# A change to a kernel

A Trainium2 kernel in Tile. Each change is traced through the code before it is run; then its result is given, and at the end why.

## The inputs

From the reference program:

~~~python
D_MODEL = 1024
BATCH = 1
SEQ = 512
DEPTH = 1
CTX_LEN = 256
GRID_W = 64
N_SUB = 3
N_MOD = 3 * N_SUB
FFN_HIDDEN = 2816
GLA_HEADS = 4
GLA_DK = 128
GLA_DV = 256
GLA_KEY = GLA_HEADS * GLA_DK
GLA_VAL = GLA_HEADS * GLA_DV
GLA_RANK = 16
GLA_TAU = 16.0
GLA_CHUNK = 64
LRU_WIDTH = 1024
LRU_BLOCKS = 8
LRU_BW = LRU_WIDTH // LRU_BLOCKS
LRU_C = 8.0
CONV_K = 4
EPS = 1e-6
IN_SIZES = (GLA_KEY, GLA_KEY, GLA_VAL, GLA_VAL, GLA_RANK, GLA_RANK,
            LRU_WIDTH, LRU_WIDTH, D_MODEL, D_MODEL)
IN_WIDTH = 2 * GLA_KEY + 2 * GLA_VAL + 2 * GLA_RANK + 2 * LRU_WIDTH + 2 * D_MODEL
kernel_name = "hybrid_gla_rglru_macaron_prefix_block"
_drawn_inputs = setup_inputs
def setup_inputs(seed: int = 0) -> dict:
    key = jax.random.key(seed)
    ks = jax.random.split(key, 32)
    nrm = jax.random.normal
    D = D_MODEL
    p = (jax.random.uniform(ks[25], (DEPTH, 2, LRU_WIDTH), minval=0.9, maxval=0.999)) ** (1.0 / LRU_C)
    return {
        "x": nrm(ks[0], (BATCH, SEQ, D)),
        "c": nrm(ks[1], (BATCH, D)),
        "ctx": nrm(ks[2], (BATCH, CTX_LEN, D)),
        "c_ctx": nrm(ks[3], (D,)),
        "w_ada": nrm(ks[4], (DEPTH, D, N_MOD * D)) * (0.5 * D ** -0.5),
        "b_ada": nrm(ks[5], (DEPTH, N_MOD * D)) * 0.02,
        "norm_w": 1.0 + 0.05 * nrm(ks[6], (DEPTH, N_SUB, D)),
        "ffn1_wi": nrm(ks[7], (DEPTH, D, 2 * FFN_HIDDEN)) * D ** -0.5,
        "ffn1_wo": nrm(ks[8], (DEPTH, FFN_HIDDEN, D)) * FFN_HIDDEN ** -0.5,
        "ffn2_wi": nrm(ks[9], (DEPTH, D, 2 * FFN_HIDDEN)) * D ** -0.5,
        "ffn2_wo": nrm(ks[10], (DEPTH, FFN_HIDDEN, D)) * FFN_HIDDEN ** -0.5,
        "w_in": nrm(ks[11], (DEPTH, D, IN_WIDTH)) * D ** -0.5,
        "gla_fup": nrm(ks[12], (DEPTH, 2, GLA_RANK, GLA_KEY)) * GLA_RANK ** -0.5,
        "gla_fb": nrm(ks[13], (DEPTH, 2, GLA_KEY)) * 0.1,
        "gla_norm_w": 1.0 + 0.05 * nrm(ks[14], (DEPTH, GLA_DV)),
        "conv_w": nrm(ks[15], (DEPTH, CONV_K, LRU_WIDTH)) * CONV_K ** -0.5,
        "conv_b": nrm(ks[16], (DEPTH, LRU_WIDTH)) * 0.02,
        "lru_wr": nrm(ks[17], (DEPTH, 2, LRU_BLOCKS, LRU_BW, LRU_BW)) * LRU_BW ** -0.5,
        "lru_br": nrm(ks[18], (DEPTH, 2, LRU_WIDTH)) * 0.02,
        "lru_wi": nrm(ks[19], (DEPTH, 2, LRU_BLOCKS, LRU_BW, LRU_BW)) * LRU_BW ** -0.5,
        "lru_bi": nrm(ks[20], (DEPTH, 2, LRU_WIDTH)) * 0.02,
        "lru_lam": jnp.log(p) - jnp.log1p(-p),
        "w_out_gla": nrm(ks[21], (DEPTH, GLA_VAL, D)) * GLA_VAL ** -0.5,
        "w_out_lru": nrm(ks[22], (DEPTH, LRU_WIDTH, D)) * LRU_WIDTH ** -0.5,
        "w_o": nrm(ks[23], (DEPTH, D, D)) * D ** -0.5,
        "final_norm_w": 1.0 + 0.05 * nrm(ks[24], (D,)),
    }
def setup_inputs(seed=0):
    import zlib
    import numpy as np
    out = dict(_drawn_inputs(seed))
    spreads = {}
    factors = {'gla_fup': 3.137,
     'gla_fb': 8.0,
     'gla_norm_w': 8.0,
     'lru_br': 64.0,
     'lru_bi': 37.34,
     'conv_b': 3.064}
    for name, (base, spread) in spreads.items():
        noise = np.random.default_rng([zlib.crc32(name.encode()), seed]).standard_normal(out[name].shape)
        drawn = base * np.exp(spread * noise) if base else spread * noise
        out[name] = __import__('jax').numpy.asarray(drawn.astype(out[name].dtype))
    for name, factor in factors.items():
        out[name] = (out[name] * factor).astype(out[name].dtype)
    return out
~~~

## The kernel

This version passes the check below. Parts that the changes do not touch are left out, as marked.

~~~python
from contextlib import ExitStack, contextmanager
from itertools import chain, cycle
import concourse.bass as bass
import concourse.tile as tile
from concourse import mybir
from concourse.masks import make_identity
from concourse._compat import with_exitstack
F32 = mybir.dt.float32
F32R = mybir.dt.float32r
I32 = mybir.dt.int32
AF = mybir.ActivationFunctionType
ALU = mybir.AluOpType
# ... lines 13 to 15 left out
P = 128
D = 1024
KT = D // P
SEQ = 512
CTX = 256
TOK = SEQ + CTX
# ... lines 22 to 26 left out
CH = 64
TAU = 16.0
EPS = 1e-6
O_Q, O_K, O_V, O_G, O_FD, O_XL, O_YL, O_GA, O_GB = 0, 512, 1024, 2048, 3072, 3104, 4128, 5152, 6176
class Block:
# ... lines 32 to 36 left out
        self.banks = ctx.enter_context(ExitStack())
# ... lines 38 to 41 left out
    def n(self, s):
        self.uid += 1
        return f"{s}_{self.uid}"
    def psum(self, pairs):
        self.banks.close()
        self.pairs = pairs
        pool = lambda n: self.banks.enter_context(self.tc.tile_pool(name=self.n("ps"), bufs=n, space=PSUM, reuse_waits="tile"))
# ... lines 49 to 54 left out
        return self.pss.tile([P, 512], F32, tag="sm", name=self.n("sm"))
    def split(self, hi, lo, src, eng=None):
        nc = self.nc
        if eng == "v":
            nc.vector.tensor_copy(hi, src)
        else:
            nc.scalar.copy(hi, src)
        rest = lambda: (nc.gpsimd if eng == "p" else nc.vector).tensor_tensor(out=lo, in0=src, in1=hi.bitcast(F32), op=ALU.subtract)
        if self.rests is None:
            rest()
        else:
            self.rests.append(rest)
    def rest(self, n=1):
        for _ in range(n):
            self.rests.pop(0)()
    @contextmanager
    def in_order(self):
# ... lines 72 to 78 stand in the diff
                if e in last:
                    self.tc.add_manual_dep(i, last[e], mybir.DependencyInfo(mybir.DependencyClass.NoSync, mybir.DependencyReason.DATA),
                                           reason="in_order")
                last[e] = i.name
    def load_raw(self, parts, kts):
        out = []
        for k in range(0, kts, 4):
            n = min(4, kts - k)
            pool, bufs = next(self.raw_pools)
            raw = pool.tile([P, 4, 256], F32, tag="raw", name=self.n("raw"), bufs=bufs)
            at = 0
            for w, r0, c0, w_cols in parts:
                src = w[r0 + k * P : r0 + (k + n) * P, c0 : c0 + w_cols].rearrange("(kt p) n -> p kt n", p=P)
                self.nc.sync.dma_start(out=raw[:, :n, at : at + w_cols], in_=src)
                at += w_cols
            out.append(raw)
        return out
    def ring(self):
        pool, bufs = next(self.piece_pools)
        t = lambda k: pool.tile([P, 512], F32R, tag="w" + k, name=self.n("w" + k), bufs=bufs)
        return t("h"), t("l")
    def load_w(self, parts, kts=KT, room=None):
        raw = self.load_raw(parts, kts)
        width = sum(p[3] for p in parts)
        out = []
        for k in range(0, kts, 2):
            h, l = (t.rearrange("p (k n) -> p k n", k=2) for t in (room or self.ring)())
            self.split(h[:, :, :width], l[:, :, :width], raw[k // 4][:, k % 4 : k % 4 + 2, :width])
            out.append((h, l))
        return out
    def stream(self, items):
        self.items = list(items)
        self.nitem = 0
        self.pending, self.live, self.rings = [], [], []
        self.held = 0
# ... lines 114 to 119 stand in the diff
        self.piece_pools, self.raw_pools = (cycle([(r[0], r[k]) for r in self.rings for _ in range(r[k])]) for k in (1, 2))
    def fetch(self, more=0):
        if self.budget is not None:
            self.budget += more
        while self.nitem < len(self.items) and self.budget != 0:
            n, make = self.items[self.nitem]
            if n == 0:
                if not self.held:
                    return
                self.held -= 1
            elif n > self.room:
                return
            self.nitem += 1
            if self.budget is not None:
                self.budget -= 1
            self.room -= n
            self.pending.append((n, make()))
    def next_w(self):
        self.fetch()
        n, w = self.pending.pop(0)
        self.live.append(n)
        return w
    def done_w(self):
        self.room += self.live.pop(0)
# ... lines 144 to 153 stand in the diff
            h, l = (t.rearrange("p (k n) -> p k n", k=2) for t in self.ring())
            self.split(h, l, raw[:, i % 2 * 2 : i % 2 * 2 + 2, :])
            return h, l
        return [(1, lambda i=i: make(i)) for i in range(4)], load
    def tile_item(self, parts, kts=KT):
        return ((kts + 1) // 2, lambda: self.load_w(parts, kts))
    def kept_item(self, parts):
        def room():
            return tuple(self.kept.tile([P, 512], F32R, tag="k" + k, name=self.n("k" + k), bufs=8) for k in "hl")
        return (0, lambda: self.load_w(parts, room=room))
    def hold(self):
        self.held += 1
        self.fetch()
    def gemm(self, jobs, segs, kts=KT, order=None, shared=False):
        nc = self.nc
        for kt in order or range(kts):
            for n, (ps, w, c0, cols) in enumerate(jobs):
                for i in range(3):
                    wk = w[kt // 2][i // 2][:, kt % 2, c0 : c0 + cols]
                    for s0, width, x in segs:
                        xs = x(kt)[(0, 1, 0)[i]]
# ... lines 175 to 180 left out
                        if shared and kt == 0 and i == 0:
                            if n:
                                self.after(ins, first)
                            first = ins
# ... lines 185 to 188 left out
            t = self.sp.tile([P, 4, P], F32, tag="ws", name=self.n("ws"), bufs=self.sums)
# ... lines 190 to 203 left out
    def half_operands(self, u):
        o = lambda k, t: lambda kt: u(k, t, kt)
        v = lambda j: lambda kt: self.T[j][kt]
        self.hx = [o(0, 0), o(1, 0), v(2), o(1, 1), v(1), v(3), v(0)]
    def half_sums(self, kt, x0, x1, last=None):
        nc, T = self.nc, self.T
        V = nc.vector
        def less(out, x, b, y):
            if b is None:
                V.tensor_tensor(out=out, in0=x, in1=y, op=ALU.subtract)
            else:
                V.scalar_tensor_tensor(out=out, in0=x, scalar=b, in1=y, op0=ALU.add, op1=ALU.subtract)
        (a, ab), (c, cb) = x1
        less(a, a, ab, x0[0])
        less(c, c, cb, a)
        less(x0[0], c, None, x0[0])
        self.split(*T[2][kt], x0[0])
        self.split(*T[1][kt], c)
        (last or V).tensor_tensor(out=c, in0=x0[1], in1=c, op=ALU.subtract)
        return a, c
    def half_gemm(self, N, out, fill):
        nc = self.nc
        banks = []
# ... lines 227 to 263 left out
    def both(self):
        return [self.useg(0), self.useg(1)]
# ... lines 266 to 270 left out
    def columns(self, g, parts):
# ... lines 272 to 274 left out
        rows = g.tile([n, P], F32, name=f"rows_{name}")
        cols = self.const.tile([P, n], F32, name=f"cols_{name}")
        at, out = 0, {}
# ... lines 278 to 281 left out
        def turn():
            ps = self.small()
            nc.tensor.transpose(ps[:, :n], rows, self.ident[:n, :n])
            nc.vector.tensor_copy(cols, ps[:, :n])
        return out, turn
    def setup(self):
# ... lines 288 to 292 left out
        v, turn = self.columns(self.tmp, (
# ... lines 294 to 315 left out
    def setup_rest(self):
        a = self.a
        v, turn = self.columns(self.tmp, (
# ... lines 319 to 336 left out
    def lru_scales(self):
        nc, c = self.nc, self.const
        V = nc.vector
# ... lines 340 to 345 left out
        V.tensor_scalar(out=g, in0=self.lam, scalar1=-1.0, scalar2=None, op0=ALU.mult)
        V.tensor_tensor(out=y, in0=self.lam, in1=g, op=ALU.max)
        V.tensor_scalar(out=y, in0=y, scalar1=100.0, scalar2=None, op0=ALU.min)
# ... lines 349 to 356 left out
        N = 9
        V.tensor_scalar(out=f, in0=y, scalar1=(-1.0) ** N / math.factorial(N), scalar2=None, op0=ALU.mult)
        for j in range(N - 1, 0, -1):
            V.scalar_tensor_tensor(out=f, in0=f, scalar=(-1.0) ** j / math.factorial(j), in1=y, op0=ALU.add, op1=ALU.mult)
        V.scalar_tensor_tensor(out=e, in0=f, scalar=1.0, in1=e, op0=ALU.add, op1=ALU.mult)
        V.tensor_scalar(out=m, in0=e, scalar1=2.0, scalar2=None, op0=ALU.add)
        V.reciprocal(out=m, in_=m)
        V.tensor_tensor(out=m, in0=m, in1=e, op=ALU.mult)
        V.tensor_tensor(out=y, in0=m, in1=m, op=ALU.mult)
        V.tensor_scalar(out=f, in0=y, scalar1=1.0 / 19, scalar2=None, op0=ALU.mult)
        for j in range(17, 2, -2):
            V.scalar_tensor_tensor(out=f, in0=f, scalar=1.0 / j, in1=y, op0=ALU.add, op1=ALU.mult)
        V.scalar_tensor_tensor(out=f, in0=f, scalar=1.0, in1=m, op0=ALU.add, op1=ALU.mult)
        V.tensor_scalar(out=g, in0=g, scalar1=0.0, scalar2=None, op0=ALU.max)
        V.scalar_tensor_tensor(out=g, in0=f, scalar=2.0, in1=g, op0=ALU.mult, op1=ALU.add)
        V.tensor_scalar(out=self.s1, in0=g, scalar1=-8.0, scalar2=None, op0=ALU.mult)
        V.tensor_scalar(out=self.s2, in0=g, scalar1=-16.0, scalar2=None, op0=ALU.mult)
        V.tensor_scalar(out=self.s1n, in0=g, scalar1=8.0, scalar2=None, op0=ALU.mult)
    def ada_parts(self, raw, k):
        t = [self.ap.tile([P, 4, 256], F32R, tag="aw" + j, name=self.n("aw" + j), bufs=3) for j in "hl"]
        self.split(*t, raw[:, 4 * k : 4 * k + 4, :])
        return t
    def ada_first(self, w):
# ... lines 380 to 383 left out
        for kt in range(KT):
            if whole:
                nc.tensor.matmul(ps[:2, :256], self.cs[:, kt, :], w[:, kt, :], start=kt == 0, stop=kt == KT - 1)
            else:
                for i in range(2):
                    nc.tensor.matmul(ps[:4, :256], self.cs4[:, kt, :], w[kt // 4][i][:, kt % 4, :],
                                     start=kt == 0 and i == 0, stop=kt == KT - 1 and i == 1)
# ... lines 391 to 397 stand in the diff
        nc = self.nc
        ps = self.small()
        for j in range(2):
            dst, r = ps[:, 2 * j : 2 * j + 2], rows[:, j * P : (j + 1) * P]
            if rows.shape[0] == 2:
# ... lines 403 to 412 left out
    def ada_load(self, chunk, t, k, bufs=2):
        raw = self.tmp.tile([P, 2, 256], F32, tag="apiece", name=self.n("apiece"), bufs=bufs)
        c0 = chunk * D + t * 256
        self.nc.sync.dma_start(out=raw, in_=self.a["w_ada"][0][k * 256 : (k + 1) * 256, c0 : c0 + 256].rearrange("(kt p) n -> p kt n", p=P))
        return raw
    def ada_mul(self, raw, acc, ns, k):
        nc = self.nc
        for kt in range(2):
# ... lines 421 to 428 left out
    def ada_raw(self, c, t):
        raw = self.ap.tile([P, KT, 256], F32, tag="araw", name=self.n("araw"), bufs=3)
# ... lines 431 to 433 left out
    def ada_gate(self):
        nc, g = self.nc, self.tmp
        raws, parts, cols = [], [], None
        for n in range(18):
            if 0 < n < 17:
# ... lines 439 to 448 left out
                if k == 3:
                    rows = g.tile([4, 256], F32, tag="arow", name=self.n("arow"), bufs=1)
# ... lines 451 to 478 left out
        row = g.tile([4, SEQ], F32, tag="ar", name=self.n("ar"), bufs=1)[:1, :w]
# ... lines 480 to 492 left out
    def ada_rest(self, jobs, extra=None, bufs=2):
# ... lines 494 to 496 left out
        rows = g.tile([32, P], F32, tag="rows", name=self.n("rows"), bufs=1)[:n]
        pieces = [(c, t, k) for c, t in jobs for k in range(4)]
        raws, todo = [], []
# ... lines 500 to 517 left out
        turn = self.setup_rest() if extra else None
# ... lines 519 to 528 left out
        for _ in range(5 if late else 2):
# ... lines 530 to 548 left out
    def sq_acc(self, kt, s, t0=0, w=None):
# ... lines 550 to 572 left out
        self.turn = ins
    def after(self, ins, first):
        self.tc.add_manual_dep(ins.ins, first.ins.name,
# ... lines 576 to 589 left out
        for kt in range(KT):
# ... lines 591 to 595 left out
    def modulate_tile(self, i, s, kt, t0, w, R, x=None):
# ... lines 597 to 603 left out
        if kt in ((2, 5, 7) if i == 2 else ()) and x is None:
# ... lines 605 to 610 left out
        self.high = nc.scalar.activation(hi, t, AF.Identity, bias=b)
        self.mark = nc.vector.scalar_tensor_tensor(out=lo, in0=t, scalar=b, in1=hi.bitcast(F32), op0=ALU.add, op1=ALU.subtract)
        return b
    def begin(self, left, side, token_pool, sums_pool, sums):
        nc, a, g = self.nc, self.a, self.tmp
        V = nc.vector
        self.setup()
        xin = []
        def load(xp, t):
            xin.append(xp.tile([P, D], F32, name=f"xin{t}"))
            nc.sync.dma_start(out=xin[t], in_=a[("x", "ctx")[t // 4]][0][t % 4 * P : (t % 4 + 1) * P, :])
        raw, part, rows, cols = {}, {}, {}, {}
        ss, m, r = (g.tile([P, 8], F32, name="s" + k) for k in "smr")
        R = g.tile([P, TOK], F32, name="R0")
        xs = self.xs = {}
        def get(*k):
            raw[k] = self.ada_raw(*k)
        def halves(*k):
            part.setdefault(k, []).append(self.ada_parts(raw[k], len(part.get(k, ()))))
        def mapped(*k):
            rows[k] = self.ada_first(part.get(k, raw[k]))
        def taken(*k):
            rows[k] = self.ada_rows(rows[k])
        def turned(*k):
            cols[k] = self.ada_turn(rows[k])
        def added(*k):
            self.ada_bias(*k, cols[k])
        def square(out, t, c, sl=slice(0, D)):
            nc.scalar.activation(out, xin[t][:, sl], AF.Square, accum_out=ss[:, c : c + 1])
        turns = {}
        def turn(t, k):
            ps = turns[t, k] = self.small()
            for kt in range(4):
                nc.tensor.transpose(ps[:, kt * P : (kt + 1) * P], xin[t][:, (4 * k + kt) * P : (4 * k + kt + 1) * P], self.ident)
# ... lines 645 to 651 stand in the diff
        def power(t0, n):
            s = slice(t0, t0 + n)
            V.tensor_scalar(out=m[:, s], in0=ss[:, s], scalar1=1.0 / D, scalar2=EPS, op0=ALU.mult, op1=ALU.add)
            nc.scalar.activation(r[:, s], m[:, s], AF.Ln)
            nc.scalar.activation(r[:, s], r[:, s], AF.Exp, scale=-0.5)
        def factors(t0, n, pool):
            s = slice(t0, t0 + n)
            V.tensor_tensor(out=m[:, s], in0=m[:, s], in1=r[:, s], op=ALU.mult)
            V.tensor_tensor(out=m[:, s], in0=m[:, s], in1=r[:, s], op=ALU.mult)
            V.scalar_tensor_tensor(out=r[:, s], in0=m[:, s], scalar=3.0, in1=r[:, s], op0=ALU.subtract, op1=ALU.mult)
            out = []
            for t in range(n):
                out.append(pool.tile([P, P], F32, tag="dg", name=self.n("dg"), bufs=n))
                V.tensor_scalar(out=out[t], in0=self.ident, scalar1=r[:, t0 + t : t0 + t + 1], scalar2=None, op0=ALU.mult)
            return out
        def spread(t0, dgs):
            ps = self.small()
            n = len(dgs)
            for t, dg in enumerate(dgs):
                nc.tensor.matmul(ps[:, t * P : (t + 1) * P], self.ones, dg, start=True, stop=True)
            nc.scalar.copy(R[:, t0 * P : (t0 + n) * P], ps[:, : n * P])
        at = slice(0, SEQ), slice(SEQ, TOK)
        bias = lambda s, kt: self.mod[:, 0, s, kt : kt + 1]
        def normed(s, kt):
            if kt not in xs:
                xs[kt] = self.act.tile([P, TOK], F32, tag="a" + "hl"[kt // 4], name=self.n("x"), bufs=4)
            h = (self.h_l, self.h_c)[s][:, kt, :]
            V.scalar_tensor_tensor(out=xs[kt][:, at[s]], in0=h, scalar=self.amul[:, 0, s, kt : kt + 1], in1=R[:, at[s]], op0=ALU.mult, op1=ALU.mult)
        def high(s, kt):
            nc.scalar.activation(self.u_hi[:, kt, at[s]], xs[kt][:, at[s]], AF.Identity, bias=bias(s, kt))
        def low(s, kt):
            V.scalar_tensor_tensor(out=self.u_lo[:, kt, at[s]], in0=xs[kt][:, at[s]], scalar=bias(s, kt),
                                   in1=self.u_hi[:, kt, at[s]].bitcast(F32), op0=ALU.add, op1=ALU.subtract)
# ... lines 685 to 691 stand in the diff
                    b = self.small()
                    banks[n, s] = [b[:, j * CTX : (j + 1) * CTX] for j in range(2)]
                else:
                    banks[n, s] = [self.small() for _ in range(2)]
# ... lines 696 to 704 stand in the diff
        xp = xl_pool.enter_context(side("xin"))
        sq = xp.tile([P, D], F32, name="sq")
        get(1, 0)
        get(0, 0)
# ... lines 709 to 730 stand in the diff
            turn(1, 0)
            turned(1, 0)
            turn(2, 0)
            turn(3, 0)
            turned(0, 0)
            dgs = factors(0, 4, xp)
            keep(1, 0)
            self.fetch(1)
            keep(3, 0)
            keep(0, 0)
            keep(2, 0)
# ... lines 742 to 752 stand in the diff
            low(0, 0)
            self.rest()
            low(0, 1)
# ... lines 756 to 909 stand in the diff
        items, held = [], []
        for k0, k1 in self.parts[i]:
            for m in range(k0, k1, 2):
                cs = m * P, HID + m * P
# ... lines 914 to 916 left out
                elif i == 0:
                    (g, lg), (u, lu) = (self.piece_items((wi, 0, c, 256)) for c in cs)
                    self.early = lg, lu
                    items += [x for p in zip(g, u) for x in p]
                else:
                    items += [self.tile_item([(wi, 0, c, 256)]) for c in cs]
            held = [self.tile_item([(wo, k0 * P, c, 256)], k1 - k0) for _ in range(2 if k1 == HM else 1) for c in range(0, D, 256)]
        return items + held
    def ffn(self, i, first, tail, fillers, after, between, tail_pool):
        nc = self.nc
        ctx = i == 0
        W = TOK if ctx else SEQ
        N = W // 2
        bufs = max(k1 - k0 for k0, k1 in self.parts[i])
        fill = lambda: next(fillers, None)
        acts, held = [], []
        def silu():
            return self.tmp.tile([P, W], F32, tag="s", name=self.n("s"), bufs=2 if ctx else 3)
        def keep(s):
            acts.append([self.act.tile([P, W], F32R, tag="a" + k, name=self.n("a" + k), bufs=bufs) for k in "hl"])
            self.split(*acts[-1], s)
        def evac_gate(pg):
            s = silu()
            for k, g in zip((0, SEQ), pg):
                w = min(SEQ, W - k)
                self.last_silu = nc.scalar.activation(s[:, k : k + w], g[:, :w], AF.Silu)
            return s
        def evac_up(s, pu):
            for k, u in zip((0, SEQ), pu):
                w = min(SEQ, W - k)
                c = s[:, k : k + w]
                nc.vector.tensor_tensor(out=c, in0=c, in1=u[:, :w], op=ALU.mult)
            keep(s)
        def half_pair(m):
            ss = [silu(), silu()]
# ... lines 952 to 967 left out
        def down(acts, group, each, then=None):
            nk = len(acts)
            segs = []
            for s, t0, w in group:
                sl = slice(s * SEQ + t0, s * SEQ + t0 + w)
                segs.append((sl.start, w, lambda kt, sl=sl: (acts[kt][0][:, sl], acts[kt][1][:, sl])))
            for t in range(4):
                w_ = self.next_w()
                os = [self.wide(W) for _ in range(2)]
# ... lines 977 to 989 left out
                    fill()
                self.done_w()
                if t == 0 and then and not ctx:
                    then()
# ... lines 994 to 1003 stand in the diff
                held.append(lambda acts=tuple(acts): down(acts, [(0, 0, SEQ)] + ([(1, 0, CTX)] if ctx else []), lambda *k: None))
                acts.clear()
        for _ in fillers:
            pass
        self.log_exp(self.last_silu)
        tail_pool()
        then = None
        for group in tail:
            down(acts, [group], after, then)
            then = lambda group=group: between(*group)
# ... lines 1014 to 1026 stand in the diff
        def products(n, segs, order=None):
            if n not in ws:
                ws[n] = self.next_w()
            self.gemm([(out[n][j], ws[n], j * P, P) for j in range(2)], segs, order=order)
        products(0, [self.useg(0, 0, N)])
        R = self.ssq[0, N]
        self.rstd_bcast(R, N, D, R)
        xs, cs = {}, []
        def sums(kt):
            a, c = self.half_sums(kt, [self.x0[kt], self.x0[kt + 4]], [xs[kt], xs[kt + 4]])
            self.split(*self.T[0][kt], a)
            cs.append(c)
        for kt in self.paired:
            x = self.tmp.tile([P, N], F32, tag="x", name=self.n("x"), bufs=8)
            xs[kt] = x, self.modulate_tile(2, 0, kt, N, N, R, x)
        for kt in range(2):
            sums(kt)
        products(1, [self.useg(0, 0, N)])
        for n in range(2):
            products(n, [self.useg(0, N, N)], self.paired)
            self.done_w()
            if n == 0:
                for kt in range(2, 4):
                    sums(kt)
        self.T[3] = [[self.x0p.tile([P, N], F32R, tag="x0", name=self.n("T3"), bufs=KT) for _ in range(2)] for _ in range(4)]
        for kt in range(4):
# ... lines 1053 to 1059 stand in the diff
        th = tmp.tile([96, 2, 512], F32R, tag="fut", name="fut", bufs=1)
        self.fu = self.gx.tile([P, 2, 512], F32R, name="fu")
        with self.tc.issue_after(self.means.ins):
            nc.vector.memset(raw, 0.0)
        for rep in range(4):
            for d in range(2):
                nc.gpsimd.dma_start(out=raw[rep * 32 + d * 16 : rep * 32 + d * 16 + 16, d, :], in_=self.a["gla_fup"][0, d])
        nc.vector.tensor_copy(self.fu, raw)
        nc.vector.tensor_copy(th[64:96], raw[64:96])
        nc.vector.tensor_tensor(out=self.fu[64:96], in0=raw[64:96], in1=th[64:96].bitcast(F32), op=ALU.subtract)
    def fd_weights(self):
        nc = self.nc
        raw = self.load_raw([(self.a["w_in"][0], 0, O_FD, 32)], KT)
        out = []
        for k in range(0, KT, 2):
            h = self.ring()[0].rearrange("p (k n) -> p k n", k=2)
            r = raw[k // 4][:, k % 4 : k % 4 + 2, :32]
            nc.scalar.copy(h[:, :, :96].rearrange("p k (r n) -> p k r n", n=32), r[:, :, None, :].to_broadcast([P, 2, 3, 32]))
            nc.vector.tensor_tensor(out=h[:, :, 96:P], in0=r, in1=h[:, :, :32].bitcast(F32), op=ALU.subtract)
            out.append(h)
        return out
    def fd_products(self, ps, w, seg):
        _, width, x = seg
        for kt in range(KT):
# ... lines 1084 to 1131 left out
        at = 0
# ... lines 1133 to 1152 left out
    def gla_g(self, ps=None):
        nc, g = self.nc, self.tmp
        gs = self.tmpb.tile([P, 2, SEQ], F32, tag="gs", name=self.n("gs"), bufs=1)
# ... lines 1156 to 1170 left out
    def gla_inner(self, dec, v):
# ... lines 1172 to 1182 left out
        for d in range(2):
            qm, km, _ = dec[d]
# ... lines 1185 to 1212 left out
    def gla_outer(self, hd, dec, v, gs, pm, states, meanwhile=iter(())):
# ... lines 1214 to 1223 left out
        sq, s1 = self.tt([SEQ]), self.tt([SEQ])
# ... lines 1225 to 1336 left out
        for _ in fillers:
# ... lines 1338 to 1340 left out
        raw = g.tile([P, 4, P], F32, tag="gwr", name=self.n("gwr"), bufs=1)
# ... lines 1342 to 1352 left out
        rows = SEQ // CH
# ... lines 1354 to 1429 left out
    def lru(self, after):
        nc = self.nc
        self.gate_w = self.lru_gate_w(0)
        xs = self.lru_in(0)
        for t in range(4):
# ... lines 1435 to 1444 left out
            if t < 3:
                xs = self.lru_in(t + 1)
# ... lines 1447 to 1500 left out
        for _ in fillers:
            pass
        return out
    def out_proj(self, mg):
# ... lines 1505 to 1507 left out
        ws = []
        for t0 in (0, SEQ // 2):
# ... lines 1510 to 1512 left out
            for t in range(4):
# ... lines 1514 to 1530 left out
                if t0 and t == 0:
                    self.x0 = [self.x0p.tile([P, w], F32, tag="x0", name=self.n("x0"), bufs=KT) for _ in range(KT)]
# ... lines 1533 to 1581 left out
    def all_items(self):
# ... lines 1583 to 1595 left out
        for t in range(4):
# ... lines 1597 to 1601 left out
            it.append(item([(w_in, 0, O_YL + t * 256, 256)]))
        it.append(item([(w_in, 0, O_GB + 512, 256)]))
        for t in range(4):
            it.append(item([(a["w_out_lru"][0], 0, t * 256, 256)]))
            if t == 0:
                it.append(item([(w_in, 0, O_GB + 768, 256)]))
        for t in range(4):
            it.append((item if t < 2 else self.kept_item)([(a["w_o"][0], 0, t * 256, 256)]))
        it += self.ffn_items(2, a["ffn2_wi"][0], a["ffn2_wo"][0])
        return it
    def run(self, ctx, dump=None):
# ... lines 1613 to 1615 left out
        right = ctx.enter_context(ExitStack())
        rpool = lambda name: right.enter_context(tc.tile_pool(name=name, bufs=1, reuse_waits="tile", side="right"))
        side = lambda name: tc.tile_pool(name=name, bufs=1, reuse_waits="tile", side="right")
        self.ssq = {}
        self.turn = self.tmpb = None
        self.tw, self.tb = SEQ, 2
        self.h_l = self.pers.tile([P, KT, SEQ], F32, name="h_l")
        self.hg = self.const.tile([P, 2, KT], F32, name="hg")
        ada = lambda c, t, n: [(c + k // 4, k % 4) for k in range(t, t + n)]
# ... lines 1625 to 1631 stand in the diff
            def token_pool():
                up = rpool("u1")
# ... lines 1634 to 1646 stand in the diff
                def tail_pool():
                    st.close()
                    right.close()
                    up, self.ucp = rpool("ul"), ExitStack()
                    self.grow(rpool("ring2"), 2, 1)
                    cp = self.ucp.enter_context(tc.tile_pool(name="uc", bufs=1, reuse_waits="tile", side="right"))
                    self.ul_hi, self.ul_lo = (up.tile([P, KT, SEQ], F32R, name="ul_" + k) for k in ("hi", "lo"))
                    self.uc_hi, self.uc_lo = (cp.tile([P, KT, CTX], F32R, name="uc_" + k) for k in ("hi", "lo"))
# ... lines 1655 to 1666 stand in the diff
        with pool("mix") as self.mix:
            self.zg = [self.mix.tile([P, SEQ], F32, tag="g", name=f"zg{k}", bufs=KT) for k in range(KT)]
            with pool("glax") as self.gx:
                with pool("fuw") as fuw:
                    self.gate_weights(fuw)
                with ExitStack() as st:
                    with side("glab") as self.tmpb:
                        with pool("gla") as self.tmp:
                            last = self.gla()
                        self.tmp = st.enter_context(pool("yg"))
                        self.y_first(last)
# ... lines 1678 to 1681 left out
            with pool("zlp") as zp:
                self.zl = [zp.tile([P, SEQ], F32, tag="z", name=f"zl{k}", bufs=KT) for k in range(KT)]
                self.zp = zp
                self.sb, sg = [], ExitStack()
                def after():
                    self.ucp.close()
                    self.sg = sg.enter_context(side("sg"))
# ... lines 1689 to 1699 left out
        with pool("act2") as self.act, pool("ffn2") as self.tmp:
            N = SEQ // 2
            self.T = [[[self.tmp.tile([P, N], F32R, name=f"T{k}{kt}{j}") for j in "hl"] for kt in range(4)] for k in range(3)] + [None]
# ... lines 1703 to 1713 left out
def kernel(**inputs):
# ... lines 1715 to 1721 left out
    for name in _INS:
        a = _np.ascontiguousarray(inputs[name])
        arrays[f"in_{name}_dram"] = a
        args.append(nc.dram_tensor(f"in_{name}_dram", a.shape, _mybir.dt.from_np(a.dtype), kind="ExternalInput").ap())
    for i, (shape, dtype) in enumerate(_OUTS):
        dt = _mybir.dt.from_np(_np.dtype(dtype))
        args.append(nc.dram_tensor(f"out_{i}_dram", shape, dt, kind="ExternalOutput").ap())
# ... lines 1729 to 1733 left out
~~~

## The check

Each version is built for the chip and then run in the instruction-level simulator with its race detector on. The run must end, and the outputs must be finite and agree with the reference within bounds. A version can fail by a data race, a semaphore race, a deadlock, NaN or inf, wrong values, a read of memory that it has not written, or a refusal by the build. The simulator fills memory that was never written with NaN and refuses most reads of bytes that still belong to an earlier tile. Tile gives a tile its slot at its first write; tiles of one tag take their slots in the order in which the code first writes them, while other ready work may be reordered; a deadlock over slots is found when the kernel is built. The race detector takes semaphore waits and drains, with what follows from them, as order. Queue order serves between TensorE's matmuls and transposes, except in the row-tile case below; on another engine it does not order a compute instruction's write after an earlier compute instruction's read, whatever the distance. It also counts as data races, when nothing orders them, two engines on one PSUM bank and 32-partition quadrant, reads included; two matmuls from different row tiles of one tiling mode into one bank and quadrant; and two Pool instructions in which different Q7 cores both read or both write the same 16 partitions, the cores being counted from each operand's start partition. A wait on an engine's compute instruction covers its earlier compute instructions. Most reads of SBUF or PSUM bytes last written under another tensor's name are refused, padding included.

## Change 1, to the kernel above

~~~diff
--- before.py
+++ after.py
@@ -72,7 +72,7 @@
         traced = self.nc.cur_bb.bb.instructions
         n = len(traced)
         yield
-        last = {}
+        last = self.lasts
         for i in traced[n:]:
             e = i.engine
             if e in ORDERED:
@@ -114,6 +114,7 @@
         self.room = 0
         self.budget = 0
         self.rests = None
+        self.lasts = {}
     def grow(self, pool, slots, raws):
         self.rings.append((pool, slots, raws))
         self.room += slots
@@ -144,10 +145,14 @@
         self.fetch()
     def piece_items(self, part):
         raws = {}
+        w, r0, c0, w_cols = part
         def load(k):
             if k not in raws:
-                w, r0, c0, w_cols = part
-                raws[k] = self.load_raw([(w, r0 + 4 * k * P, c0, w_cols)], 4)[0]
+                pool, bufs = next(self.raw_pools)
+                raws[k] = pool.tile([P, 4, 256], F32, tag="raw", name=self.n("raw"), bufs=bufs)
+                for i in range(2):
+                    r = r0 + (4 * i + 2 * k) * P
+                    self.nc.sync.dma_start(out=raws[k][:, 2 * i : 2 * i + 2, :w_cols], in_=w[r : r + 2 * P, c0 : c0 + w_cols].rearrange("(kt p) n -> p kt n", p=P))
             return raws[k]
         def make(i):
             raw = load(i // 2)
@@ -391,7 +396,7 @@
         return ps[:n, :256]
     def ada_rows(self, ps):
         n = ps.shape[0]
-        rows = self.tmp.tile([4, 256], F32, tag="arow", name=self.n("arow"), bufs=3)
+        rows = self.tmp.tile([4, 256], F32, tag="arow", name=self.n("arow"), bufs=2)
         self.nc.scalar.copy(rows[:n], ps)
         return rows[:n]
     def ada_turn(self, rows):
@@ -645,7 +650,7 @@
         def keep(t, k):
             dst = (self.h_l, self.h_c)[t // 4][:, 4 * k : 4 * k + 4, t % 4 * P : (t % 4 + 1) * P]
             v = turns[t, k].rearrange("p (k n) -> p k n", n=P)
-            if t % 2:
+            if (t + k * (t > 3)) % 2:
                 nc.scalar.copy(dst, v)
             else:
                 V.tensor_copy(dst, v)
@@ -685,7 +690,7 @@
         def biased(s, kt):
             x = xs[kt][:, at[s]]
             nc.scalar.activation(x, x, AF.Identity, bias=bias(s, kt))
-        banks, w = {}, ([], [])
+        banks, w = {}, ({}, {})
         def bank(n, s):
             if (n, s) not in banks:
                 if s:
@@ -696,9 +701,14 @@
             return banks[n, s]
         def products(n, s, *kts):
             for kt in kts:
-                if len(w[n]) <= kt // 2:
-                    w[n].append(self.next_w())
+                if kt // 2 not in w[n]:
+                    w[n][kt // 2] = self.next_w()
                 self.gemm([(bank(n, s)[j], w[n], j * P, P) for j in range(2)], [(0, *self.useg(s)[1:])], order=[kt], shared=s == 1)
+        def done(n):
+            for _ in range(n):
+                self.done_w()
+        araw = ExitStack()
+        self.ap = araw.enter_context(left("araw"))
         xs_pool = ExitStack()
         cp = xs_pool.enter_context(left("xctx"))
         xl_pool = ExitStack()
@@ -709,22 +719,19 @@
         for t in range(4):
             load(xp, t)
         self.early[0](0)
-        get(1, 1)
+        get(1, 2)
         self.early[1](0)
-        get(0, 1)
-        for t in range(4, 6):
-            load(cp, t)
         self.rests = []
         with self.in_order():
             mapped(1, 0)
-            square(sq, 0, 0)
+            for t in range(4):
+                square(sq, t, t)
+            get(0, 2)
+            for t in range(4, 6):
+                load(cp, t)
             taken(1, 0)
-            square(sq, 1, 1)
-            square(sq, 2, 2)
-            get(1, 2)
             mapped(0, 0)
-            get(0, 2)
-            square(sq, 3, 3)
+            get(1, 1)
             power(0, 4)
             taken(0, 0)
             turn(0, 0)
@@ -742,11 +749,12 @@
             spread(0, dgs)
             added(1, 0)
             added(0, 0)
-            mapped(1, 1)
             for t in range(4):
                 turn(t, 1)
+            mapped(1, 2)
             xl_pool.close()
             token_pool()
+            keep(1, 1)
             for kt in range(2):
                 normed(0, kt)
                 high(0, kt)
@@ -756,154 +764,161 @@
             self.fetch(1)
             self.rest()
             products(0, 0, 0, 1)
-            get(1, 3)
-            taken(1, 1)
-            keep(1, 1)
+            get(0, 1)
+            keep(3, 1)
+            halves(0, 2)
+            halves(0, 2)
+            taken(1, 2)
             keep(0, 1)
-            halves(0, 1)
-            keep(3, 1)
-            self.rest()
             keep(2, 1)
+            self.rest(2)
             products(1, 0, 0)
-            turned(1, 1)
-            added(1, 1)
-            halves(0, 1)
-            self.rest()
+            turned(1, 2)
+            added(1, 2)
             products(1, 0, 1)
             self.fetch(2)
-            mapped(0, 1)
-            get(0, 3)
             self.early[0](1)
+            get(1, 3)
             self.rest(2)
-            bank(0, 1)
-            bank(1, 1)
+            mapped(0, 2)
             junk = self.small()
             for t in range(4, 6):
                 for k in range(2):
                     square(junk, t, t + 2 * k, slice(k * 512, (k + 1) * 512))
             V.tensor_tensor(out=ss[:, 4:6], in0=ss[:, 4:6], in1=ss[:, 6:8], op=ALU.add)
             power(4, 2)
-            halves(1, 2)
+            dgs = factors(4, 2, cp)
+            halves(1, 1)
+            halves(1, 1)
+            taken(0, 2)
+            self.rest(2)
+            turn(4, 0)
+            turn(4, 1)
+            turned(0, 2)
+            turn(5, 0)
+            keep(4, 1)
+            added(0, 2)
+            keep(4, 0)
+            normed(0, 4)
+            keep(5, 0)
+            spread(4, dgs)
+            turn(5, 1)
+            high(0, 4)
+            normed(0, 5)
+            high(0, 5)
+            low(0, 4)
+            low(0, 5)
+            keep(5, 1)
+            mapped(1, 1)
+            self.early[1](1)
+            get(0, 3)
+            taken(1, 1)
+            products(0, 0, 4, 5)
+            products(1, 0, 4, 5)
+            halves(0, 1)
+            halves(0, 1)
+            for k in (0, 4):
+                for kt in (k, k + 1):
+                    normed(1, kt)
+                    high(1, kt)
+                for kt in (k, k + 1):
+                    low(1, kt)
+            self.rest(2)
+            self.fetch(2)
+            self.rest(2)
+            for kt in (0, 4):
+                for s in range(2):
+                    biased(s, kt)
+            for kt in range(2):
+                for n in range(2):
+                    products(n, 1, kt)
+            done(2)
+            mapped(0, 1)
+            xs_pool.close()
+            sums_pool(0, araw)
+            rests, self.rests = self.rests, None
+            sums(0, 0)
+            self.rests = rests
+            turned(1, 1)
             taken(0, 1)
-            dgs = factors(4, 2, g)
-            turn(4, 0)
+            added(1, 1)
+            products(0, 1, 4)
+            products(1, 1, 4)
             turned(0, 1)
             added(0, 1)
             for kt in range(2, 4):
                 normed(0, kt)
                 high(0, kt)
-            keep(4, 0)
-            low(0, 2)
-            low(0, 3)
-            turn(4, 1)
-            halves(1, 2)
-            keep(4, 1)
-            self.rest(2)
-            products(0, 0, 2)
-            turn(5, 0)
-            keep(5, 0)
-            products(0, 0, 3)
-            turn(5, 1)
-            keep(5, 1)
-            products(1, 0, 2)
-            spread(4, dgs)
-            products(1, 0, 3)
-            mapped(1, 2)
-            self.early[1](1)
-            for kt in range(4):
-                normed(1, kt)
-                high(1, kt)
-            for kt in range(4):
-                low(1, kt)
-            taken(1, 2)
-            halves(0, 2)
-            halves(0, 2)
-            self.rest(2)
-            self.fetch(2)
-            products(0, 1, 0)
-            turned(1, 2)
-            added(1, 2)
-            products(1, 1, 0)
-            products(0, 1, 1)
-            products(1, 1, 1)
-            mapped(0, 2)
-            taken(0, 2)
-            self.rest(2)
-            for _ in range(2):
-                self.done_w()
-            products(0, 1, 2)
-            turned(0, 2)
-            added(0, 2)
-            for kt in range(4, 6):
-                normed(0, kt)
-                high(0, kt)
-            low(0, 4)
-            low(0, 5)
-            products(1, 1, 2)
-            products(0, 1, 3)
-            products(1, 1, 3)
-            for kt in range(4, 6):
-                normed(1, kt)
-                high(1, kt)
-            low(1, 4)
-            low(1, 5)
+                low(0, kt)
+            products(0, 1, 5)
+            products(1, 1, 5)
+            done(2)
             halves(1, 3)
             halves(1, 3)
             self.rest(2)
-            for _ in range(2):
-                self.done_w()
-            for s, kt in ((0, 0), (0, 4), (1, 0), (1, 4)):
-                biased(s, kt)
-            products(0, 0, 4, 5)
+            halves(0, 3)
+            self.rest()
+            products(0, 0, 2, 3)
+            for kt in range(2, 4):
+                normed(1, kt)
+                high(1, kt)
+            for kt in range(2, 4):
+                low(1, kt)
             mapped(1, 3)
             taken(1, 3)
             halves(0, 3)
-            halves(0, 3)
+            self.rest()
+            products(1, 0, 2, 3)
+            self.fetch(2)
             self.rest(2)
-            self.fetch(2)
-            products(1, 0, 4)
+            mapped(0, 3)
             turned(1, 3)
             added(1, 3)
-            self.rest(2)
-            products(1, 0, 5)
-            mapped(0, 3)
             taken(0, 3)
-            xs_pool.close()
-            sums_pool()
-            self.rests = None
-            sums(0)
-            products(0, 1, 4)
+            for kt in (1, 5):
+                for s in range(2):
+                    biased(s, kt)
+            sums_pool(1, araw)
+            products(0, 1, 2)
+            products(1, 1, 2)
             turned(0, 3)
             added(0, 3)
             for kt in range(6, 8):
                 normed(0, kt)
                 high(0, kt)
-            low(0, 6)
-            low(0, 7)
+                low(0, kt)
+            products(0, 1, 3)
+            products(1, 1, 3)
+            done(2)
             for kt in range(6, 8):
                 normed(1, kt)
                 high(1, kt)
-            low(1, 6)
-            low(1, 7)
-            products(1, 1, 4)
-            products(0, 1, 5)
-            products(1, 1, 5)
-            for s, kt in ((0, 1), (0, 5), (1, 1), (1, 5)):
-                biased(s, kt)
-            sums(1)
-        def last(n):
-            products(n, 0, 6, 7)
-            products(n, 1, 6, 7)
-            if n:
+            for kt in range(6, 8):
+                low(1, kt)
+            self.rests = None
+            self.fetch(2)
+            sums(1, 0)
+        def last(evac_gate, evac_up):
+            with self.in_order():
                 for kt in (2, 6, 3, 7):
                     for s in range(2):
                         biased(s, kt)
+                products(0, 0, 6, 7)
+                products(0, 1, 6, 7)
+                sums(2, 0)
+                both = lambda n: zip(bank(n, 0), bank(n, 1))
+                gs = [evac_gate(x) for x in both(0)]
+                sums(3, 0)
+                for kt in range(2):
+                    sums(kt, 1)
+                products(1, 0, 6, 7)
+                products(1, 1, 6, 7)
+                self.budget = None
+                done(2)
+                for s, x in zip(gs, both(1)):
+                    evac_up(s, x)
                 for kt in range(2, 4):
-                    sums(kt)
-                self.budget = None
-                for _ in range(4):
-                    self.done_w()
-            return [[b for b in x] for x in zip(bank(n, 0), bank(n, 1))]
+                    sums(kt, 1)
         return last
     parts = ([(0, 4), (4, 8), (8, 12), (12, 14), (14, 18), (18, 22)], [], [(0, 8), (8, 16), (16, 22)])
     def ffn_items(self, i, wi, wo):
@@ -994,10 +1009,7 @@
         for k0, k1 in self.parts[i]:
             for m in range(k0, k1, 2):
                 if m == 0:
-                    g, rest = first()
-                    ss = [evac_gate(x) for x in g]
-                    for s, u in zip(ss, rest()):
-                        evac_up(s, u)
+                    first(evac_gate, evac_up)
                 else:
                     half_pair(m)
             if k1 < HM:
@@ -1014,13 +1026,23 @@
         then()
     def wide(self, w):
         return [self.small() for _ in range(0, w, SEQ)]
-    def sums_both(self, kt):
+    def sums_both(self, kt, part):
         N = TOK // 2
-        x = [self.xs[kt], self.xs[kt + 4]]
-        a, c = self.half_sums(kt, [y[:, :N] for y in x], [(y[:, N:], None) for y in x])
-        self.split(*self.T[3][kt], c)
-        self.split(*self.T[0][kt], a)
-    def first_latent(self):
+        V, T = self.nc.vector, self.T
+        x, y = self.xs[kt], self.xs[kt + 4]
+        x0, x1, y0, y1 = x[:, :N], x[:, N:], y[:, :N], y[:, N:]
+        less = lambda out, p, q: V.tensor_tensor(out=out, in0=p, in1=q, op=ALU.subtract)
+        if part:
+            less(y1, y0, y1)
+            self.split(*T[3][kt], y1)
+            self.split(*T[0][kt], x1)
+        else:
+            less(x1, x1, x0)
+            less(y1, y1, x1)
+            less(x0, y1, x0)
+            self.split(*T[2][kt], x0)
+            self.split(*T[1][kt], y1)
+    def first_latent(self, evac_gate, evac_up):
         nc, N = self.nc, SEQ // 2
         out = [[self.wide(SEQ), self.wide(SEQ)] for _ in range(2)]
         ws = {}
@@ -1053,7 +1075,8 @@
             self.split(*self.T[3][kt], cs[kt])
         self.ssq = {}
         self.half_operands(lambda k, t, kt: tuple(y[:, 4 * k + kt, t * N : (t + 1) * N] for y in (self.ul_hi, self.ul_lo)))
-        return out[0], lambda: out[1]
+        for s, u in zip([evac_gate(x) for x in out[0]], out[1]):
+            evac_up(s, u)
     def gate_weights(self, tmp):
         nc = self.nc
         raw = tmp.tile([P, 2, 512], F32, tag="fur", name="fur", bufs=1)
@@ -1625,7 +1648,7 @@
         self.psum(0)
         self.stream(self.all_items())
         self.grow(ctx.enter_context(pool("ring1")), 6, 3)
-        with pool("ws") as self.sp, pool("ctxp") as cp, pool("act1") as self.act:
+        with pool("ctxp") as cp, pool("act1") as self.act:
             self.h_c = cp.tile([P, KT, CTX], F32, name="h_c")
             N = TOK // 2
             self.sums = 4
@@ -1634,13 +1657,18 @@
                 self.u_hi, self.u_lo = (up.tile([P, KT, TOK], F32R, name="u_" + k) for k in ("hi", "lo"))
                 self.ul_hi, self.ul_lo, self.uc_hi, self.uc_lo = (
                     u[:, :, c] for c in (slice(0, SEQ), slice(SEQ, TOK)) for u in (self.u_hi, self.u_lo))
-            with pool("load") as self.tmp, ExitStack() as ar:
-                self.ap = ar.enter_context(pool("araw"))
-                def sums_pool():
-                    ar.close()
-                    tp = rpool("sums1")
-                    self.T = [[[u[:, kt, N:] for u in (self.u_hi, self.u_lo)] for kt in range(4)]]
-                    self.T += [[[tp.tile([P, N], F32R, name=f"T{k}{kt}{j}") for j in "hl"] for kt in range(4)] for k in range(1, 4)]
+            with pool("load") as self.tmp:
+                self.T = [[None] * 4 for _ in range(4)]
+                def sums_pool(i, araw):
+                    if i:
+                        araw.close()
+                    tp = rpool(f"sums{i}")
+                    for kt in (2 * i, 2 * i + 1):
+                        self.T[0][kt] = [u[:, kt, N:] for u in (self.u_hi, self.u_lo)]
+                        for k in range(1, 4):
+                            self.T[k][kt] = [tp.tile([P, N], F32R, name=f"T{k}{kt}{j}") for j in "hl"]
+                    if i:
+                        self.sp = rpool("ws")
                 last = self.begin(pool, side, token_pool, sums_pool, self.sums_both)
             with ExitStack() as st:
                 self.tmp = st.enter_context(pool("ffn1"))
@@ -1655,12 +1683,9 @@
                     self.tmp = st.enter_context(pool("ffn1t"))
                     self.tw, self.tb = SEQ, 4
                 rest = chain(self.ada_gate(), self.ada_rest(ada(3, 0, 8), True), self.ada_rest(ada(5, 0, 8)))
-                def first():
-                    def rest():
-                        u = last(1)
-                        self.half_operands(lambda k, t, kt: tuple(y[:, 4 * k + kt, t * N : (t + 1) * N] for y in (self.u_hi, self.u_lo)))
-                        return u
-                    return last(0), rest
+                def first(*evac):
+                    last(*evac)
+                    self.half_operands(lambda k, t, kt: tuple(y[:, 4 * k + kt, t * N : (t + 1) * N] for y in (self.u_hi, self.u_lo)))
                 self.ffn(0, first, [(0, 0, SEQ), (1, 0, CTX)], rest, self.sq_acc,
                          lambda s, t0, w: self.gla_first() if s else self.modulate(1, 0), tail_pool)
                 dump("h1", self.h_l, self.h_c)
~~~

### Trace

1. Hunks in order.
   - `in_order`: `last = self.lasts`, and `stream` sets `self.lasts = {}`.
   - `piece_items.load`: one raw tile (tag `raw`) filled by two DMAs with new row offsets.
   - `ada_rows`: tag `arow` goes from 3 to 2 buffers.
   - `keep`: engine choice for context tokens.
   - `begin`: `w` becomes dicts; `done`; `araw` pool opened there; whole schedule reordered; `last` evacuates itself.
   - `ffn`: now calls `first(evac_gate, evac_up)`; `first_latent`, `first`: new signature.
   - `sums_both`: split into two parts.
   - `run`: `ws` moved to the right side; T tiles in pools `sums0`, `sums1`.

2. Weight pieces. `r = r0 + (4 * i + 2 * k) * P`: k=0 puts row tiles 0,1 in raw columns 0:2 and 4,5 in 2:4; k=1 puts 2,3 and 6,7. `make(i)` reads `load(i // 2)` at `i % 2 * 2`, so pieces 0..3 hold kt (0,1), (4,5), (2,3), (6,7). Does `next_w` meet them in that order? Items are zipped g0,u0,g1,u1,... First uses are n=0 kt 0, n=1 kt 0, n=0 kt 4, n=1 kt 4, n=0 kt 2, n=1 kt 2, n=0 kt 6, n=1 kt 6. This matches, and `w[n][kt // 2]` keys 0,2,1,3 fit gemm's `w[kt // 2]`. Both DMAs write disjoint halves of the tile before the split reads.

3. Accumulation order is now kt 0,1,4,5,2,3,6,7. Kt 0 is still first in every bank and 7 last. The start flag lies in omitted gemm lines; printed `shared and kt == 0 and i == 0` orders the shared bank's two openers, and kt 0 remains first there. The Trainium skill says a first matmul clears its bank's bits, so the shared-bank ordering matters; `order=[kt]` and `shared=s == 1` are unchanged.

4. Ring room is 6. The budget starts at 0 (`stream`), so the fetches are 1,1,2 (room 2), then 2 (room 0), then `done(2)` twice (room 4), then 2 (room 2), `done(2)` (room 4), then `fetch(2)`, which may take the first following items. Could that prefetch steal a slot still needed? The released pieces g0..u2 have all their matmuls written earlier, and pending stays FIFO with g3,u3 in front. `last` does `done(2)`: 6+2 = 8 pieces. The count closes.

5. Raw tiles, 3 buffers: `early[1](1)` is the fourth and takes the slot of `early[0](0)`. Its readers g0 and g1, low parts included, ran through `rest(2)` after the third fetch, before it.

6. `rests` queue: piece g0 then `rest()`, u0 then `rest()`, `halves(0, 2)` twice then `rest(2)`, fetch(2) then `rest(2)`, (1,1) twice, (0,1) twice, fetch(2), each followed by two. Around `sums(0, 0)` the list is empty and set aside, so the sums subtract at once. Then (1,3) two and two, (0,3) one and one twice, fetch two and two. It is empty when set to None.

7. `araw`, 3 buffers, order (1,0),(0,0),(1,2),(0,2),(1,1),(0,1),(1,3),(0,3). Fourth needs `mapped(1, 0)`, fifth `mapped(0, 0)`, sixth `mapped(1, 2)`, seventh the halves of (0,2) with rest, eighth those of (1,1). Each is written earlier. `aw`, 3 buffers: tile 4 needs `mapped(0, 2)`, tile 6 `mapped(1, 1)`, tile 8 `mapped(0, 1)`, tile 10 `mapped(1, 3)`; the second `halves(0, 3)` stands just after `taken(1, 3)`. No circular wait.

8. `arow`, 2 buffers: `taken(1, 2)` follows `turned(1, 0)`; (0,2) follows (0,0); (1,1) follows `turned(1, 2)`; (0,1) follows `turned(0, 2)`; (1,3) follows (1,1); (0,3) follows (0,1). It holds.

9. PSUM small tiles, assuming 8 banks since `psum(0)` leaves no pairs (pool lines omitted). Tightest place: banks (0,0) and (1,0) hold 4, then turn(4,0), turn(4,1), turned(0,2), turn(5,0) make 8; `keep(4, 1)` frees one, and `added(0, 2)`, `keep(4, 0)`, `keep(5, 0)` free three before `spread`. Later 6 banks plus `mapped(0, 1)` plus `turned(1, 1)` make 8, and `taken(0, 1)` frees one. The same for (0,3) and (1,3). Never 9.

10. Modulation inputs. `normed(0, 4)` needs ada column block 2: `added(1, 2)` and `added(0, 2)` precede. Kt 2,3 follow `added(0, 1)`, kt 6,7 follow `added(0, 3)`. `h_l` second half: keeps (1,1),(3,1),(0,1),(2,1) precede. Context `normed(1, ...)` follows all four keeps and `spread(4, dgs)`. `keep`'s ACT branch reads PSUM, legal for ScalarE.

11. `biased` overwrites xs in place. Is any `low` still to read the unbiased value? For (0,4) both streams' low calls stand before; for (1,5) likewise; 2,6,3,7 are biased in `last` after all lows. Closed.

12. `sums_both`: part 0 gives x1 = x1-x0, y1 = y1-x1, x0 = y1-x0, T2 from x0, T1 from y1. Part 1 gives y1 = y0-y1, T3 from y1, T0 from x1. That is the old algebra, with y0 untouched. T0 overwrites `u[:, kt, N:]` for kt 0..3; in `last`, `sums(0, 1)` comes before `products(1, 0, 6, 7)`, but those read kt 6,7 only, and kt 0..3 products were all written in `begin`.

13. Tags `ah`/`al`, 4 buffers: `evac_up` creates the first two acts before `sums(2, 1)`. Their slots come from the xs tiles freed by `sums(0, 1)` and `sums(1, 1)` (xs 0,1 and 4,5), both written earlier. Only two acts are created, so xs 2,3,6,7 are not needed. This ordering is the likeliest place for a deadlock, and it holds.

14. Space while araw remains open under `sums0`: 12 tiles of 384*4 = 1536 give 18432 bytes. Gone against the earlier peak with `xctx` open: ws 4*2048 = 8192, xin 4 and 5 8192, dg 2*512 = 1024, one arow 1024, together 18432. The peak is equal. While `xctx` is open, the new total is lower: ws and one arow are gone, and dg only moved. `sums1` plus ws (26624) come after araw's 49152 is freed.

15. Pool lifetimes: left stack closes xctx, then araw, then load: LIFO. `xs_pool.close()` follows the last use of xin 4,5 and dg. `self.sp` is set in `sums_pool(1)`, before half pairs; `right.close()` runs after fillers end and the last pairs are done. Whether `ws` is used in the tail lies in omitted lines; `down` as printed shows no use.

16. `self.lasts` adds edges from earlier to later written instructions only, agreeing with slot order, so no cycle. `first_latent` takes and calls both evac functions; all gates still precede all ups. Shapes of `both(n)` match the old zip.

17. Forecast: no fault found in printed lines. The riskiest new access is the acts' reuse of xs slots inside `last`, closed by `for kt in range(2): sums(kt, 1)` before `evac_up`. Residual doubt sits in omitted lines (PSUM pool size, gemm flags, `ws` use). A pass is expected.

Verdict before the run: it passes the check (chance of passing: 82 in 100).

### Result

The version passed the check. It also gave the right result on a Trainium2 chip.

## Why change 1 passed

A near version deadlocked:

~~~text
DeadlockException: Deadlock detected!
Tile sm_69_416 (needed by I-417, InstMatmult from kernel.py::676) is waiting for a slot of tag 'sm' of pool 'ps_1' (bufs=8); all of that tag's slots are held by sm_36_284, sm_37_285, sm_44_313, sm_45_314, sm_62_388, sm_63_393, sm_65_402, sm_66_407.
Tile raw_111_781 (needed by I-782, InstDMACopy from kernel.py::92) is waiting for a slot of tag 'raw' of pool 'ring1' (bufs=3); all of that tag's slots are held by raw_110_779, raw_51_338, raw_71_445.
If the tiles on a line above must be live at the same time, raise bufs= for their tag or give some of them another tag.
  line 1752, in kernel: with _tile.TileContext(nc) as tc:
~~~

From that version to this one:

~~~diff
--- before.py
+++ after.py
@@ -651,5 +651,5 @@
             dst = (self.h_l, self.h_c)[t // 4][:, 4 * k : 4 * k + 4, t % 4 * P : (t % 4 + 1) * P]
             v = turns[t, k].rearrange("p (k n) -> p k n", n=P)
-            if t % 2:
+            if (t + k * (t > 3)) % 2:
                 nc.scalar.copy(dst, v)
             else:
@@ -793,21 +793,21 @@
             taken(0, 2)
             self.rest(2)
-            for t in range(4, 6):
-                for k in range(2):
-                    turn(t, k)
-                if t == 4:
-                    turned(0, 2)
-                    added(0, 2)
-            for kt in range(4, 6):
-                normed(0, kt)
+            turn(4, 0)
+            turn(4, 1)
+            turned(0, 2)
+            turn(5, 0)
+            keep(4, 1)
+            added(0, 2)
+            keep(4, 0)
+            normed(0, 4)
+            keep(5, 0)
             spread(4, dgs)
-            for kt in range(4, 6):
-                high(0, kt)
-            for k in range(2):
-                keep(5, k)
+            turn(5, 1)
+            high(0, 4)
+            normed(0, 5)
+            high(0, 5)
             low(0, 4)
             low(0, 5)
-            for k in range(2):
-                keep(4, k)
+            keep(5, 1)
             mapped(1, 1)
             self.early[1](1)
@@ -910,4 +910,6 @@
                 gs = [evac_gate(x) for x in both(0)]
                 sums(3, 0)
+                for kt in range(2):
+                    sums(kt, 1)
                 products(1, 0, 6, 7)
                 products(1, 1, 6, 7)
@@ -916,5 +918,5 @@
                 for s, x in zip(gs, both(1)):
                     evac_up(s, x)
-                for kt in range(4):
+                for kt in range(2, 4):
                     sums(kt, 1)
         return last
~~~

The tightest place is the eight PSUM slots of tag `sm` around `spread(4, dgs)`. Banks (0,0) and (1,0) hold four, and the turns of tokens 4 and 5 want four more. Here `keep(4, 1)`, `keep(4, 0)` and `keep(5, 0)` are written before `spread(4, dgs)`, so slots are free for its tile.

The near version wrote all four turns first and every keep after `spread`. Its message fits: sm_69 (I-417, a matmul) waits while eight tiles are held, likely four accumulators and the four turns. `spread` ends in a ScalarE copy to `R`. Under `in_order`, `high` and `keep(5, k)` (`nc.scalar.copy` under `t % 2`) queue behind that copy. `keep(4, k)` on VectorE comes after `low`, which needs `high`. So every release waited for the matmul that needed a slot. The raw_111 line is likely a consequence.

The next risk is tags `ah`/`al`, four slots each, all held by `xs`. `evac_up` needs two of each, freed by `for kt in range(2): sums(kt, 1)` written before it. The near version had all four `sums(kt, 1)` after `evac_up`, likely a second deadlock (not run).

The rule is from the code and message: under ordered engines, a slot's release must not stand behind the instruction that waits for it.

The trace in hindsight. The forecast was right. Step 9 decided it: four accumulators plus turn(4,0), turn(4,1), turned(0,2) and turn(5,0) make eight, and the keeps free slots before `spread`. Step 13 closed the `ah`/`al` reuse. Step 16 is a thin argument: the near version's ordering edges also ran from earlier to later written instructions, yet it deadlocked, because the releases were written after the waiting tile.

The message confirms step 9's assumed `bufs=8`. Steps 3 and 15 rested on left-out lines for the gemm flags and the use of `ws`; the simulator pass shows no failure from them there, and the separate chip result was also right.

To carry over. When a schedule with per-engine order edges is rearranged, count the live tiles of each tag at its fullest point and check that the instructions freeing a slot are not ordered, directly or through another engine, behind the one that needs it.
